# A change to a kernel

A Trainium2 kernel in raw Bass. Each change is traced through the code before it is run; then its result is given, and at the end why.

## The inputs

From the reference program:

~~~python
D_MODEL = 2048
BATCH = 1
SEQ = 256
DEPTH = 1
MEM_LEN = 256
HEAD_DIM = 128
DIFF_HEADS = 8
DIFF_HALF = HEAD_DIM // 2
DIFF_WIDTH = DIFF_HEADS * HEAD_DIM
MOBA_HEADS = 8
MOBA_WIDTH = MOBA_HEADS * HEAD_DIM
D_MIX = DIFF_WIDTH + MOBA_WIDTH
IN_COLS = 3 * DIFF_WIDTH + 3 * MOBA_WIDTH + D_MIX
MOBA_BLOCK = 256
MOBA_TOPK = 3
MOBA_Q_CHUNK = 32
DENSE_Q_BLOCK = 128
MEM_HEADS = 4
MEM_WIDTH = MEM_HEADS * HEAD_DIM
EPS = 1e-6
SPLITS = [DIFF_WIDTH, 2 * DIFF_WIDTH, 3 * DIFF_WIDTH,
          3 * DIFF_WIDTH + MOBA_WIDTH, 3 * DIFF_WIDTH + 2 * MOBA_WIDTH,
          3 * DIFF_WIDTH + 3 * MOBA_WIDTH]
kernel_name = "hybrid_diffattn_moba_gated_memxattn"
_drawn_inputs = setup_inputs
def setup_inputs(seed: int = 0) -> dict:
    key = jax.random.key(seed)
    ks = jax.random.split(key, 16)
    f32 = jnp.float32
    def w(k, shape, fan_in):
        return jax.random.normal(k, shape, f32) * fan_in ** -0.5
    def gain(k, shape):
        return 1.0 + 0.02 * jax.random.normal(k, shape, f32)
    return {
        "x": jax.random.normal(ks[0], (BATCH, SEQ, D_MODEL), f32),
        "mem": jax.random.normal(ks[1], (BATCH, MEM_LEN, D_MODEL), f32),
        "norm_mix_g": gain(ks[2], (DEPTH, D_MODEL)),
        "w_in": w(ks[3], (DEPTH, D_MODEL, IN_COLS), D_MODEL),
        "lambda_q1": 0.1 * jax.random.normal(ks[4], (DEPTH, DIFF_HALF), f32),
        "lambda_k1": 0.1 * jax.random.normal(ks[5], (DEPTH, DIFF_HALF), f32),
        "lambda_q2": 0.1 * jax.random.normal(ks[6], (DEPTH, DIFF_HALF), f32),
        "lambda_k2": 0.1 * jax.random.normal(ks[7], (DEPTH, DIFF_HALF), f32),
        "subln_g": gain(ks[8], (DEPTH, HEAD_DIM)),
        "w_out": w(ks[9], (DEPTH, D_MIX, D_MODEL), D_MIX),
        "norm_mem_g": gain(ks[10], (DEPTH, D_MODEL)),
        "mem_norm_g": gain(ks[11], (DEPTH, D_MODEL)),
        "w_q_mem": w(ks[12], (DEPTH, D_MODEL, MEM_WIDTH), D_MODEL),
        "w_kv_mem": w(ks[13], (DEPTH, D_MODEL, 2 * MEM_WIDTH), D_MODEL),
        "w_o_mem": w(ks[14], (DEPTH, MEM_WIDTH, D_MODEL), MEM_WIDTH),
        "final_g": gain(ks[15], (D_MODEL,)),
    }
def setup_inputs(seed=0):
    import zlib
    import numpy as np
    out = dict(_drawn_inputs(seed))
    spreads = {}
    factors = {'norm_mix_g': 4.109,
     'lambda_k1': 5.593,
     'lambda_q2': 5.852,
     'subln_g': 8.0,
     'norm_mem_g': 8.0,
     'mem_norm_g': 8.0,
     'final_g': 2.744}
    for name, (base, spread) in spreads.items():
        noise = np.random.default_rng([zlib.crc32(name.encode()), seed]).standard_normal(out[name].shape)
        drawn = base * np.exp(spread * noise) if base else spread * noise
        out[name] = __import__('jax').numpy.asarray(drawn.astype(out[name].dtype))
    for name, factor in factors.items():
        out[name] = (out[name] * factor).astype(out[name].dtype)
    return out
~~~

## The kernel

This version passes the check below. Parts that the changes do not touch are left out, as marked.

~~~python
from contextlib import ExitStack
import concourse.bass as bass
from concourse import mybir
F32 = mybir.dt.float32
F32R = mybir.dt.float32r
I32 = mybir.dt.int32
U16 = mybir.dt.uint16
ACT = mybir.ActivationFunctionType
ALU = mybir.AluOpType
AX = mybir.AxisListType
P = 128
SEQ = 256
DM = 2048
NT = SEQ // P
KO = DM // P
COLS = 512
GK = 4
NG = KO // GK
HEADS = 8
PAIRS = 2 * HEADS // 2
KIND_PAIRS = HEADS // 2
HALF_D = P // 2
PAIR_HALVES = 4 * NG
SPLITS = 4
RAW = 8
EPS = 1e-6
LAM_INIT = 0.2
MASKED = -3.0e38
DIFF_SCALE = float(HALF_D) ** -0.5
HEAD_SCALE = float(P) ** -0.5
RSQRT_SEED = float(0x5F3759DF)
RSQRT_STEPS = 10
class Kind:
    def __init__(self, name, maps, scale, first_pair):
        self.name, self.maps, self.scale, self.first_pair = name, maps, scale, first_pair
        self.diff = maps == 2
DIFF = Kind("diff", 2, DIFF_SCALE, 0)
MOBA = Kind("moba", 1, HEAD_SCALE, KIND_PAIRS)
TAIL = ([("out", 0, g) for g in range(3)] + [("out", 1, g) for g in range(3)]
# ... lines 40 to 45 left out
STREAM = [(what, n, g, hf) for what, n, g in TAIL for hf in range(2)] + [
    ("wo", n, 0, hf) for n in range(4) for hf in range(2)]
BLOCKS = (("x", 0, 4), ("x", 1, 6), ("x", 2, 4), ("x", 3, 6))
TURNS = (("mem", 0), ("mem", 1), ("mem", 2), ("mem", 3), ("x1", 0), ("x1", 1), ("x1", 2), ("x1", 3))
TURN_SPLIT = ((12, 13), (14, 15), (16, 17), (20, 21), (23, 24), (27, 28), (33, 34), (39, 39))
TURN_MERGE = (15, 18, 20, 26, 27, 31, 36, 42)
TURN_OUT = (19, 22, 25, 29, 30, 32, 40, 43)
KM_TURN = (44, 45)
WO_PIECES = (((0, 512, 2), (512, 512, 3), (1024, 512, 4), (1536, 512, 5)),
             ((0, 512, 0), (512, 512, 1), (1024, 512, 6), (1536, 256, 7), (1792, 256, 2)))
X_PARTS = ((0, 256), (256, 512), (512, 1024), (1024, 1536), (1536, 2048))
LAST_PIECE = (1, len(WO_PIECES[1]) - 1)
OUT_DVE = (slice(0, 256), slice(256, 768))
OUT_ACT = (slice(768, 1280), slice(1280, WO_PIECES[1][-1][0]))
OUT_LAST = slice(WO_PIECES[1][-1][0], DM)
WARM_UP = (5, 4, 2)
QK_TURN_AT = 1
Y_TURN_AT = 6
P_TURN_AT = (10, 11)
MEM_LOAD_AT = 14
class Slots:
    def __init__(self, values, y, yT_made, yT):
        self.values, self.y, self.yT_made, self.yT = values, y, yT_made, yT
        self.squares, self.chain, self.split = values + 2, y - 1, y + 2
WINDOW = Slots(6, 10, None, 15)
LAST = Slots(5, 8, 8, 11)
def done_at(what, n, g):
    return TAIL_HALF0 + 2 * (TAIL.index((what, n, g)) + 1)
def wait(engine, semaphore, value):
    if isinstance(value, int) and value <= 0:
        return
    engine.wait_ge(semaphore, value)
def program(nc, x, mem, norm_mix_g, w_in, lambda_q1, lambda_k1, lambda_q2, lambda_k2,
            subln_g, w_out, norm_mem_g, mem_norm_g, w_q_mem, w_kv_mem, w_o_mem, final_g, out):
    with ExitStack() as ctx:
        def sbuf(name, shape, dtype=F32):
            return ctx.enter_context(nc.sbuf_tensor(name, shape, dtype))
        def sem(name):
            return ctx.enter_context(nc.semaphore(name))
        w_raw = sbuf("w_raw", [P, RAW, GK // 2, COLS])
        w_hi = sbuf("w_hi", [P, SPLITS, GK // 2, COLS], F32R)
        w_lo = sbuf("w_lo", [P, SPLITS, GK // 2, COLS], F32R)
        aT = sbuf("aT", [P, KO, 2, SEQ], F32R)
        aT_hi, aT_lo = aT[:, :, 0, :], aT[:, :, 1, :]
        yT_hi = sbuf("yT_hi", [P, KO, SEQ], F32R)
        yT_lo = sbuf("yT_lo", [P, KO, SEQ], F32R)
        cT_hi = sbuf("cT_hi", [P, GK, SEQ], F32R)
        cT_lo = sbuf("cT_lo", [P, GK, SEQ], F32R)
# ... lines 94 to 102 left out
        pool = sbuf("pool", [P, 9 * COLS])
        ident = sbuf("ident", [P, P])
        dist = sbuf("dist", [P, SEQ])
        slopes = sbuf("slopes", [P, 2 * HEADS])
        mix_gain = sbuf("mix_gain", [KO, P])
        gains = sbuf("gains", [2 * KO + 1, P])
        gainsT = sbuf("gainsT", [P, 3 * KO + 1])
        small = sbuf("small", [P, 160])
        wo_hi = yT_hi[:, :, :].rearrange("p k s -> p (k s)").rearrange("p (h k n) -> p h k n", k=GK // 2, n=COLS)
# ... lines 112 to 166 left out
        def columns(start, *shape):
            return carve(small, start, *shape)
# ... lines 169 to 212 left out
        ps = ctx.enter_context(nc.psum_tensor("ps", [P, 8, COLS], F32))
        x_loaded = [sem(f"x_loaded{n}") for n in range(len(X_PARTS))]
        mem_loaded = sem("mem_loaded")
        mix_gain_loaded = sem("mix_gain_loaded")
        gains_loaded = sem("gains_loaded")
        warm_ready = sem("warm_ready")
        lam_loaded = sem("lam_loaded")
# ... lines 220 to 227 left out
        consts_ready = sem("consts_ready")
        gainsT_made = sem("gainsT_made")
        gainsT_ready = sem("gainsT_ready")
        block_made = sem("block_made")
        block_hi = sem("block_hi")
# ... lines 233 to 324 left out
        def qm_rows(g, hf):
            if g == 1:
                return kT_rows[:, 2 * hf:2 * hf + 2], (qT_hi, qT_lo)[hf], 0
            if g == 0:
                return cT_hi, cT_lo, 2 * hf
            return yT_hi, yT_lo, (g - 2) * GK + 2 * hf
        def merged_rows(b):
            source, n = TURNS[b]
            return mems[:, :, n * COLS:(n + 1) * COLS] if source == "mem" else block_planes[b % 2]
        def turn_operands(b, k):
            source, n = TURNS[b]
            rows_k = merged_rows(b)[:, :, k * P:(k + 1) * P]
            if source == "x1":
                his, los, at_k = qm_rows(n, k // 2)
                hi, lo = his[:, at_k + k % 2], los[:, at_k + k % 2]
            else:
                hi, lo = aT_hi[:, GK * n + k], aT_lo[:, GK * n + k]
            gain = {"x1": KO, "mem": 2 * KO}[source] + GK * n + k
            by_tile = "p (t q) -> p t q"
            return rows_k, hi.rearrange(by_tile, q=P), lo.rearrange(by_tile, q=P), gainsT[:, gain:gain + 1]
        block = ctx.enter_context(nc.Block())
        @block.sync
        def _(sp):
            SLABS = {("diff", 0): (0, 1), ("diff", 1): (2, 6), ("moba", 0): (3, 4), ("moba", 1): (5, 7)}
            def load_pair_half(kind, pair, local, n):
                wait(sp, lo_made, PAIR_HALVES * pair + n - RAW + 1)
                for part, slab in enumerate(SLABS[kind.name, n // (2 * NG)]):
                    sp.dma_start(w_raw[:, n % RAW, :, part * 2 * P:(part + 1) * 2 * P],
                                 in_slabs[n % (2 * NG)][:, :, slab, bass.ds(2 * P * local, 2 * P)]
                                 ).then_inc(half_loaded[n % RAW], 16)
            def load_x(n):
                a, b = X_PARTS[n]
                sp.dma_start(xs[:, :, a:b], x_tiles[:, :, a:b]).then_inc(x_loaded[n], 16)
            def turn_probabilities(a, u):
                sp.wait_ge(planes_ready, 2 * a + u + 1)
                sp.nop(nofuse=True)
                sp.dma_start_transpose(probT_planes[:, u].rearrange("p (i q) -> p i q", q=P), prob_planes[:, u]
                                       ).then_inc(planes_turned[u], 16)
            def turn_qk(a, t):
                sp.wait_ge(qk_planes_ready, 2 * a + t + 1)
                sp.nop(nofuse=True)
                sp.dma_start_transpose(qkT_planes[:, t].rearrange("p (i q) -> p i q", q=P), qk_planes[:, t]
                                       ).then_inc(qk_turned[t], 16)
            def turn_y(a):
                sp.wait_ge(y_planes_ready, a + 1)
                sp.nop(nofuse=True)
                sp.dma_start_transpose(yT_planes.rearrange("p t c -> p (t c)").rearrange("p (i q) -> p i q", q=P),
                                       y_planes.rearrange("p t c -> p (t c)")).then_inc(y_turned, 16)
            def turns(n, j, y_too=True):
                if n == QK_TURN_AT:
                    for t in range(NT):
                        turn_qk(j - 1, t)
                if n == Y_TURN_AT and y_too:
                    turn_y(j - 2)
                if n in P_TURN_AT:
                    turn_probabilities(j - 1, n - P_TURN_AT[0])
            load_x(0)
            for n in range(PAIR_HALVES):
                load_pair_half(DIFF, 0, 0, n)
                if n in (0, 1, 3, 5):
                    load_x((n + 1) // 2 + 1)
                if n == 5:
                    for row, vec in ((0, norm_mem_g), (KO, mem_norm_g)):
                        sp.dma_start(gains[row:row + KO, :], vec[0].rearrange("(k p) -> k p", p=P)
                                     ).then_inc(gains_loaded, 16)
                    sp.dma_start(gains[2 * KO:2 * KO + 1, :], subln_g).then_inc(gains_loaded, 16)
                if n == 6:
                    for i, vec in enumerate((lambda_q1, lambda_k1, lambda_q2, lambda_k2)):
                        sp.dma_start(lam_in[:, i], vec[0].partition_broadcast(P)).then_inc(lam_loaded, 16)
            for n in range(PAIR_HALVES):
                load_pair_half(DIFF, 1, 1, n)
                turns(n, 1, False)
            with sp.Fori(2, KIND_PAIRS) as j:
                for n in range(PAIR_HALVES):
                    load_pair_half(DIFF, j, j, n)
                    turns(n, j)
            with sp.Fori(KIND_PAIRS, PAIRS) as j:
                for n in range(PAIR_HALVES):
                    load_pair_half(MOBA, j, j - KIND_PAIRS, n)
                    turns(n, j)
            for i, (what, n, g, hf) in enumerate(STREAM):
                first_col = n * COLS + (COLS if what == "vm" else 0)
                sp.wait_ge(lo_made, TAIL_HALF0 + i - RAW + 1)
                for k in range(GK // 2):
                    sp.dma_start(w_raw[:, i % RAW, k], tail_groups[what][2 * g + hf][:, k, first_col:first_col + COLS]
                                 ).then_inc(half_loaded[i % RAW], 16)
                if i < PAIR_HALVES:
                    turns(i, PAIRS)
                for b in range(len(TURNS)):
                    for t in range(NT):
                        if i == TURN_SPLIT[b][t] + 9:
                            sp.wait_ge(turn_planes, NT * b + t + 1)
                            sp.dma_start_transpose(block_planesT[b % 2][:, t].bitcast(U16)
                                                   .rearrange("p (i q) -> p i q", q=P),
                                                   block_planes[b % 2][:, t].bitcast(U16)
                                                   ).then_inc(turn_landed[b % 2][t], 16)
                for t in range(NT):
                    if i == KM_TURN[t] + 9:
                        sp.wait_ge(km_planes_ready, t + 1)
                        sp.dma_start_transpose(km_planesT[:, t].bitcast(U16).rearrange("p (i q) -> p i q", q=P),
                                               km_planes[:, t].bitcast(U16)).then_inc(km_turned[t], 16)
                if i == MEM_LOAD_AT:
                    sp.wait_ge(probT_ready, 2 * PAIRS)
                    sp.dma_start(mems[:, :, :], mem_tiles).then_inc(mem_loaded, 16)
            sp.wait_ge(lo_made, TAIL_HALF0 + WO_HALF0 + 2)
            sp.dma_start(final_gs, final_g.partition_broadcast(P)).then_inc(final_g_loaded, 16)
            sp.wait_ge(out_ready[0], 1)
            sp.dma_start(out_tiles[:, 0, :], result[:, 0, :]).then_inc(out_stored, 16)
            for cols, engine, count in ((OUT_DVE[0], 0, 2), (OUT_ACT[0], 1, 1), (OUT_DVE[1], 0, 3),
                                        (OUT_ACT[1], 1, 2), (OUT_LAST, 0, 4)):
                sp.wait_ge(out_ready[engine], count)
                sp.dma_start(out_tiles[:, 1, cols], result[:, 1, cols]).then_inc(out_stored, 16)
            sp.wait_ge(out_stored, 16 * 6)
        CONSTS = 2 + 2 * HEADS
        @block.gpsimd
        def _(pool_e):
            pool_e.memset(ident[:, :], 0.0).then_inc(ident_ready, 1)
            pool_e.memset(warm, 0.0).then_inc(warm_ready, 1)
            pool_e.iota(dist[:, :], pattern=[[1, SEQ]], base=-P, channel_multiplier=-1,
                        allow_small_or_imprecise_dtypes=True).then_inc(consts_ready, 1)
            pool_e.wait_ge(ident_ready, 1)
            pool_e.affine_select(out=ident[:, :], in_=ident[:, :], compare_op=ALU.not_equal, fill=1.0,
                                 base=0, pattern=[[-1, P]], channel_multiplier=1).then_inc(ident_ready, 1)
            pool_e.wait_ge(consts_ready, 1)
            pool_e.affine_select(out=dist[:, :], in_=dist[:, :], compare_op=ALU.is_ge, fill=MASKED,
                                 base=P, pattern=[[-1, SEQ]], channel_multiplier=1).then_inc(consts_ready, 1)
            for h in range(HEADS):
                for kind in range(2):
                    pool_e.memset(slopes[:, kind * HEADS + h:kind * HEADS + h + 1],
                                  2.0 ** (-8.0 * (h + 1) / HEADS)).then_inc(consts_ready, 1)
        @block.tensor
        def _(pe):
            def half_group(half, slot, banks, hi, lo, k0, first, last):
                first_half = isinstance(half, int) and half == 0
                if first_half:
                    pe.wait_ge(first_lo, 1)
                else:
                    wait(pe, lo_made, half + 1)
                for k in range(GK // 2):
                    if first_half and k == 1:
                        pe.wait_ge(lo_made, 1)
                    for t in range(NT):
                        tok = slice(t * P, (t + 1) * P)
                        acc = ps[:, banks[t], :]
                        pe.matmul(acc, hi[:, k0 + k, tok], w_hi[:, slot, k], start=first and k == 0, stop=False)
                        pe.matmul(acc, hi[:, k0 + k, tok], w_lo[:, slot, k], start=False, stop=False)
                        m = pe.matmul(acc, lo[:, k0 + k, tok], w_hi[:, slot, k], start=False,
                                      stop=last and k == GK // 2 - 1)
                m.then_inc(half_done, 1)
            def keep_busy(count):
                with pe.Fori(0, count):
                    pe.matmul(ps[:, 2, 0:P], ident[:, :], ident[:, :], start=True, stop=True)
            def transpose_block(b):
                source, n, bank = BLOCKS[b]
                rows_of = {"x": xs, "mem": mems, "x1": xs}[source]
                before = [c for c in range(b) if BLOCKS[c][2] == bank]
                if source == "x" and n > 0:
                    pe.wait_ge(x_loaded[n + 1], 16)
                if source == "mem":
                    pe.wait_ge(mem_loaded, 16)
                if source == "x1":
                    pe.wait_ge(x1_ready, NT * (n + 1))
                if before:
                    pe.wait_ge(block_lo, 2 * (before[-1] + 1))
                for i in range(2):
                    if source == "x" and n == 0:
                        pe.wait_ge(x_loaded[i], 16)
                    for k in range(2):
                        for t in range(NT):
                            col = n * COLS + (2 * i + k) * P
                            m = pe.transpose(ps[:, bank + i, (k * NT + t) * P:(k * NT + t + 1) * P],
                                             rows_of[:, t, col:col + P], ident[:, :])
                    m.then_inc(block_made, 1)
                    if source == "x" and n == 0:
                        keep_busy(WARM_UP[1 + i])
            def attend_scores(n, a, kind):
                if n == 13:
                    pe.wait_ge(qkT_ready, 2 * a + 2)
                    wait(pe, y_ready, a)
                    for u in range(2):
                        parts = [slice(c * HALF_D, (c + 1) * HALF_D) if kind.diff else slice(0, P)
                                 for c in range(kind.maps)]
                        for lhs, rhs, first, last in ((qT_hi, 0, True, False), (qT_hi, 1, False, False),
                                                      (qT_lo, 0, False, True)):
                            for c, part in enumerate(parts):
                                pe.matmul(ps[:, 4 + 2 * u + c, 0:SEQ], lhs[part, u, P:SEQ], kT_parts[part, u, rhs],
                                          start=first, stop=last)
                        for c, part in enumerate(parts):
                            pe.matmul(ps[:, 4 + 2 * u + c, SEQ:2 * SEQ], qT_hi[part, u, 0:P],
                                      kT_parts[part, u, :, 0:P], start=True, stop=False)
                        for c, part in enumerate(parts):
                            m = pe.matmul(ps[:, 4 + 2 * u + c, SEQ + P:2 * SEQ], qT_lo[part, u, 0:P],
                                          kT_parts[part, u, 0, 0:P], start=False, stop=True)
                        m.then_inc(scores_made, 1)
            def attend_values(n, a, slots):
                if n == slots.values:
                    pe.wait_ge(v_ready, 2 * a + 2)
                    for u in range(2):
                        pe.wait_ge(probT_ready, 2 * a + u + 1)
                        head = slice(u * P, (u + 1) * P)
                        for t, i, kt in ((0, 2, 0), (1, 0, 0), (1, 1, 1)):
                            m = pe.matmul(ps[:, 4 + u, t * P:(t + 1) * P], probT[:, u, i], v_sb[:, kt, head],
                                          start=kt == 0, stop=kt == t)
                        m.then_inc(pv_made, 1)
                if n == slots.yT_made:
                    pe.wait_ge(y_ready, a + 1)
                    for u in range(2):
                        for t in range(NT):
                            m = pe.transpose(ps[:, 6, (u * NT + t) * P:(u * NT + t + 1) * P],
                                             y_sb[:, t, u * P:(u + 1) * P], ident[:, :])
                    m.then_inc(yT_made, 1)
            def pair_window(j, kind, first=False):
                for n in range(PAIR_HALVES):
                    within = n % (2 * NG)
                    if n == 0:
                        wait(pe, qk_planes_ready, 2 * j)
                    if n == PAIR_HALVES // 2:
                        if first:
                            pe.wait_ge(gainsT_ready, 3)
                        wait(pe, v_ready, 2 * j)
                    if first and n < PAIR_HALVES // 2:
                        pe.wait_ge(block_lo, n + 1)
                    half_group(PAIR_HALVES * j + n, n % SPLITS, (0, 1) if n < PAIR_HALVES // 2 else (2, 3),
                               aT_hi, aT_lo, within * (GK // 2), within == 0, within == 2 * NG - 1)
                    if first:
                        if n in (0, 2, 4):
                            transpose_block(1 + n // 2)
                        if n == 5:
                            pe.wait_ge(gains_loaded, 48)
                            pe.transpose(ps[:, 2, 0:2 * KO + 1], gains[:, :], ident[0:2 * KO + 1, 0:2 * KO + 1]
                                         ).then_inc(gainsT_made, 1)
                        if n == 9:
                            pe.wait_ge(r_rows_ready, 1)
                            for t in range(NT):
                                m = pe.transpose(ps[:, 6, t * P:(t + 1) * P], r_rows[:, t], ident[:, :])
                            m.then_inc(r_row_made, 1)
                    else:
                        attend_values(n, j - 1, WINDOW)
                    attend_scores(n, j, kind)
            pe.wait_ge(ident_ready, 2)
            keep_busy(WARM_UP[0])
            pe.wait_ge(mix_gain_loaded, 16)
            pe.transpose(ps[:, 3, 0:KO], mix_gain[:, :], ident[0:KO, 0:KO]).then_inc(gainsT_made, 1)
            transpose_block(0)
            pair_window(0, DIFF, True)
            with pe.Fori(1, KIND_PAIRS) as j:
                pair_window(j, DIFF)
            with pe.Fori(KIND_PAIRS, PAIRS) as j:
                pair_window(j, MOBA)
            banks_of = {("out", 0): (0, 1), ("out", 1): (2, 3), ("out", 2): (0, 1), ("out", 3): (2, 3),
                        ("qm", 0): (6, 7), ("km", 0): (4, 5), ("vm", 0): (2, 3)}
            operand = {"out": (yT_hi, yT_lo), "km": (aT_hi, aT_lo), "vm": (aT_hi, aT_lo)}
            for w, (what, n, g) in enumerate(TAIL):
                if (what, n, g) == ("out", 0, 0):
                    pe.wait_ge(qk_planes_ready, 2 * PAIRS)
                    pe.wait_ge(yT_ready, PAIRS - 1)
                if (what, n, g) == ("out", 1, 0):
                    pe.wait_ge(v_ready, 2 * PAIRS)
                if (what, n, g) == ("out", 2, 0):
                    pe.wait_ge(x1_ready, NT * 1)
                if (what, n, g) == ("out", 3, 0):
                    pe.wait_ge(x1_ready, NT * 2)
                if what == "km":
                    pe.wait_ge(turn_lo, 2 * (TURNS.index(("mem", g)) + 1))
                if what == "vm" and g == 0:
                    pe.wait_ge(x1_ready, NT * 4)
                if what == "qm":
                    pe.wait_ge(turn_lo, 2 * (TURNS.index(("x1", g)) + 1))
                for hf in range(2):
                    if (what, n, g, hf) == ("out", 0, 3, 1):
                        pe.wait_ge(yT_ready, PAIRS)
                    if what == "qm":
                        hi, lo, k0 = qm_rows(g, hf)
                    else:
                        hi, lo = operand[what]
                        k0 = g * GK + hf * (GK // 2)
                    half_group(TAIL_HALF0 + 2 * w + hf, (2 * w + hf) % SPLITS, banks_of[what, n], hi, lo, k0,
                               g == 0 and hf == 0, g == NG - 1 and hf == 1)
                    if 2 * w + hf <= 9:
                        attend_values(2 * w + hf, PAIRS - 1, LAST)
                if (what, n, g) == ("vm", 0, 0):
                    pe.wait_ge(qm_ready, NT)
                    pe.wait_ge(km_ready, NT)
                    for h in range(4):
                        for t in range(NT):
                            m = pe.transpose(ps[:, 4 + h // 2, ((h % 2) * NT + t) * P:((h % 2) * NT + t + 1) * P],
                                             qm_sb[:, t, h * P:(h + 1) * P], ident[:, :])
                        if h % 2:
                            m.then_inc(qmT_made, 1)
# ... lines 614 to 621 left out
                if what == "vm" and g >= 2:
                    t = g - 2
                    pe.wait_ge(pm_ready, t + 1)
                    for kb in range(2):
                        for h in range(4):
                            m = pe.transpose(ps[:, (6, 4)[t] + kb, h * P:(h + 1) * P],
                                             pm_sb[:, t, h, kb * P:(kb + 1) * P], ident[:, :])
                        m.then_inc(pmT_made, 1)
            def memory_output(t):
# ... lines 631 to 647 left out
                def split_rows(h):
                    half = 2 * (col // COLS) + h // 2
                    cols = slice(col % COLS, col % COLS + width)
                    if half < SPLITS:
                        return wo_hi[:, half, h % 2, cols], wo_lo[:, half, h % 2, cols]
                    return w_hi[:, half % SPLITS, h % 2, cols], w_lo[:, half % SPLITS, h % 2, cols]
# ... lines 654 to 672 left out
        def _(act):
# ... lines 674 to 686 left out
            def block_hi_bank(b, i):
                source, n, bank = BLOCKS[b]
                first_gain = {"x": 0, "x1": KO, "mem": 2 * KO}[source]
                act.wait_ge(block_made, 2 * b + i + 1)
                for k in (2 * i, 2 * i + 1):
                    into = cT_hi[:, k] if source == "x1" else aT_hi[:, GK * n + k]
                    gain = first_gain + GK * n + k
                    m = act.activation(into, ps[:, bank + i, (k % 2) * SEQ:(k % 2 + 1) * SEQ], ACT.Identity,
                                       scale=gainsT[:, gain:gain + 1])
                m.then_inc(block_hi, 1)
            def split_turn(b, t):
# ... lines 698 to 726 left out
            def chunk_b_out(a, t):
                gate = ps[:, 2 + t, 2 * P:4 * P]
                act.activation(sig_sb[:, t], gate, ACT.Exp, scale=neg_r_x[:, t:t + 1])
                act.activation(gate_sb[:, t], gate, ACT.Identity, scale=r_x[:, t:t + 1]).then_inc(gate_ready, 1)
                act.activation(v_sb[:, t], ps[:, 2 + t, 0:2 * P], ACT.Identity, scale=r_x[:, t:t + 1]
                               ).then_inc(v_ready, 1)
            def merge_probabilities(a):
                for u in range(2):
                    act.wait_ge(planes_turned[u], 16 * a + 16)
                    act.nop(nofuse=True)
                    act.activation(probT[:, u].rearrange("p i q -> p (i q)").bitcast(U16)
                                   .rearrange("p (c h) -> p h c", h=2),
                                   probT_planes[:, u].rearrange("p (h c) -> p h c", h=2), ACT.Copy
                                   ).then_inc(probT_ready, 1)
            def merge_qk(a, t):
                act.wait_ge(qk_turned[t], 16 * a + 16)
                act.nop(nofuse=True)
                act.activation(qkT_sb[:, :, t * P:(t + 1) * P].bitcast(U16)
                               .rearrange("p i (q h) -> p h i q", h=2),
                               qkT_planes[:, t].rearrange("p (h i q) -> p h i q", h=2, q=P), ACT.Copy
                               ).then_inc(qk_merged, 1)
            def merge_y(a):
                act.wait_ge(y_turned, 16 * a + 16)
                act.nop(nofuse=True)
                for t in range(NT):
                    act.activation(yT_sb[:, :, t * P:(t + 1) * P].bitcast(U16)
                                   .rearrange("p u (q h) -> p h u q", h=2),
                                   yT_planes[:, t].rearrange("p (h u q) -> p h u q", h=2, q=P), ACT.Copy
                                   ).then_inc(y_merged, 1)
            def alibi_pair(a):
                if isinstance(a, int) and a == 0:
                    act.wait_ge(consts_ready, CONSTS)
                wait(act, max_ready, 2 * a)
                for u in range(2):
                    act.activation(alibi[:, u], dist[:, :], ACT.Identity, scale=slopes[:, bass.ds(2 * a + u, 1)]
                                   ).then_inc(alibi_ready, 1)
            def attend_scores(n, a, kind):
                if n == 8:
                    act.wait_ge(half_done, PAIR_HALVES * a + PAIR_HALVES // 2)
                    for t in range(NT):
                        act.activation(qk_planes[:, t].rearrange("p (h c) -> p h c", h=2),
                                       ps[:, t, :].bitcast(U16).rearrange("p (c h) -> p h c", h=2), ACT.Copy
                                       ).then_inc(qk_planes_ready, 1)
                if n == 9:
                    alibi_pair(a)
                if n in (10, 11):
                    merge_qk(a, n - 10)
                if n == 12:
                    act.wait_ge(qk_merged, 2 * a + 2)
                    act.activation(qT_hi[:, :, :], qkT_sb[:, 0:2], ACT.Copy).then_inc(qkT_hi_ready, 1)
                    act.wait_ge(k_scaled, a + 1)
                    act.activation(kT_parts[:, :, 0, :], qkT_sb[:, 2:4], ACT.Copy).then_inc(qkT_hi_ready, 1)
                if n == 15:
                    exponentials(a, 0, kind)
# ... lines 781 to 784 left out
                        cols = slice(0, SEQ) if t == 1 else slice(SEQ, SEQ + P)
                        m = act.activation(prob_sb[:, u, c, cols], prob_sb[:, u, c, cols], ACT.Exp,
                                           bias=neg_max[:, u, t, c:c + 1], accum_out=exp_sum[:, c, u, t:t + 1])
                m.then_inc(exp_ready, 1)
            def attend_values(n, a, kind, slots):
                if n == 0:
                    exponentials(a, 1, kind)
                if n in (1, 2):
                    u = n - 1
                    if kind.diff:
                        act.wait_ge(attn_ready, 2 * (a - kind.first_pair) + u + 1)
                    else:
                        act.wait_ge(exp_ready, 2 * a + u + 1)
                    act.activation(prob_planes[:, u].rearrange("p (h c) -> p h c", h=2),
                                   prob_sb[:, u, 0, :].bitcast(U16).rearrange("p (c h) -> p h c", h=2), ACT.Copy
                                   ).then_inc(planes_ready, 1)
                if n in (2, 3):
                    if n == 2:
                        act.wait_ge(half_done, PAIR_HALVES * (a + 1))
                    chunk_b_out(a, n - 2)
                if n == 4:
                    merge_probabilities(a)
                if n == slots.squares and kind.diff:
                    for u in range(2):
                        act.wait_ge(pv_made, 2 * a + u + 1)
                        for t in range(NT):
                            m = act.activation(junk[:, (2 * u + t) * P:(2 * u + t + 1) * P],
                                               ps[:, 4 + u, t * P:(t + 1) * P],
                                               ACT.Square, accum_out=o_sq[:, u, t:t + 1])
                        m.then_inc(o_summed, 1)
                if n == slots.split and slots.yT_made is None:
                    act.wait_ge(y_ready, a + 1)
                    act.activation(y_planes.rearrange("p t (h c) -> p t h c", h=2),
                                   y_sb.bitcast(U16).rearrange("p t (c h) -> p t h c", h=2), ACT.Copy
                                   ).then_inc(y_planes_ready, 1)
                if n == slots.yT:
                    gain = sub_gain[:, 0:1] if kind.diff else 1.0
                    yT = yT_sb
                    if slots.yT_made is None:
                        merge_y(a)
                        act.wait_ge(y_merged, 2 * a + 2)
                    else:
                        act.wait_ge(yT_made, 1)
                        yT = ps[:, 6, :].rearrange("p (u s) -> p u s", s=SEQ)
                    act.activation(yT_hi[:, bass.ds(2 * a, 2), :], yT, ACT.Identity, scale=gain
                                   ).then_inc(yT_hi_ready, 1)
            def pair_window(j, before, kind):
                for n in range(PAIR_HALVES):
                    split_hi(PAIR_HALVES * j + n + 2, n + 2, 2 * j)
                    attend_values(n, j - 1, before, WINDOW)
                    attend_scores(n, j, kind)
            act.dma_start(mix_gain[:, :], norm_mix_g[0].rearrange("(k p) -> k p", p=P)).then_inc(mix_gain_loaded, 16)
            act.wait_ge(warm_ready, 1)
            act.activation(warm, warm, ACT.Exp).then_inc(warm_ready, 1)
            act.wait_ge(gainsT_ready, 1)
            block_hi_bank(0, 0)
            split_hi(0, 0, 0)
            block_hi_bank(0, 1)
            split_hi(1, 1, 0)
            block_hi_bank(1, 0)
            split_hi(2, 2, 0)
            block_hi_bank(1, 1)
            for n in range(PAIR_HALVES):
                if n in (3, 4, 5, 6):
                    block_hi_bank((n + 1) // 2, (n + 1) % 2)
                if n > 0:
                    split_hi(n + 2, n + 2, 0)
                if n == 4:
                    for part_loaded in x_loaded:
                        act.wait_ge(part_loaded, 16)
                if n in (4, 5):
                    act.activation(junk_row, xs[:, n - 4, :], ACT.Square,
                                   accum_out=x_sq[:, n - 4:n - 3]).then_inc(x_summed, 1)
                    act.wait_ge(x_summed, n - 3)
                if n == 10:
                    act.wait_ge(lam_dots, 2)
                    act.activation(lam_exp, lam_dot, ACT.Exp).then_inc(lam_exps, 1)
                attend_scores(n, 0, DIFF)
            act.wait_ge(r_x_ready, 1)
            with act.Fori(1, KIND_PAIRS) as j:
                pair_window(j, DIFF, DIFF)
            pair_window(KIND_PAIRS, DIFF, MOBA)
            with act.Fori(KIND_PAIRS + 1, PAIRS) as j:
                pair_window(j, MOBA, MOBA)
            for i in range(2 * len(TAIL)):
                split_hi(TAIL_HALF0 + i + 2, i + 2, 2 * PAIRS, True)
                if i <= LAST.yT:
                    attend_values(i, PAIRS - 1, MOBA, LAST)
                for b in range(len(TURNS)):
                    for t in range(NT):
                        if i == TURN_SPLIT[b][t]:
                            split_turn(b, t)
                    if i == TURN_OUT[b]:
                        turn_out_hi(b)
                if i in KM_TURN:
                    t = i - KM_TURN[0]
                    act.wait_ge(km_ready, NT)
                    act.wait_ge(turn_lo, 2 * len(TURNS))
                    act.activation(km_planes[:, t].bitcast(U16).rearrange("p (h c) -> p h c", h=2),
                                   km_sb[:, t].bitcast(U16).rearrange("p (c h) -> p h c", h=2), ACT.Copy
                                   ).then_inc(km_planes_ready, 1)
                if i in (31, 35, 36, 41):
                    n = {31: 0, 35: 1, 36: 2, 41: 3}[i]
                    act.wait_ge(x1_ready, NT * (n + 1))
                    for t in range(NT):
# ... lines 890 to 956 left out
        def _(dve):
            def split_lo(half, i, tail=False):
                over_yT = tail and i in range(WO_HALF0, WO_HALF0 + SPLITS)
                hi = wo_hi[:, i - WO_HALF0] if over_yT else w_hi[:, i % SPLITS]
                lo = wo_lo[:, i - WO_HALF0] if over_yT else w_lo[:, i % SPLITS]
                if isinstance(half, int) and half == 0:
                    dve.wait_ge(first_hi, 1)
                    dve.tensor_tensor(lo[:, 0], w_raw[:, 0, 0], hi[:, 0].bitcast(F32), ALU.subtract
                                      ).then_inc(first_lo, 1)
                    dve.wait_ge(hi_made, 1)
                    dve.tensor_tensor(lo[:, 1], w_raw[:, 0, 1], hi[:, 1].bitcast(F32), ALU.subtract
                                      ).then_inc(lo_made, 1)
                    return
                dve.wait_ge(hi_made, half + 1)
                dve.tensor_tensor(lo, w_raw[:, i % RAW], hi.bitcast(F32), ALU.subtract).then_inc(lo_made, 1)
            def block_lo_bank(b, i):
                source, n, bank = BLOCKS[b]
                first_gain = {"x": 0, "x1": KO, "mem": 2 * KO}[source]
                dve.wait_ge(block_hi, 2 * b + i + 1)
                for k in (2 * i, 2 * i + 1):
# ... lines 977 to 979 left out
                    m = dve.scalar_tensor_tensor(lo, ps[:, bank + i, (k % 2) * SEQ:(k % 2 + 1) * SEQ],
                                                 gainsT[:, gain:gain + 1], hi.bitcast(F32),
                                                 ALU.mult, ALU.subtract)
                m.then_inc(block_lo, 1)
            def merge_turn(b):
                for t in range(NT):
                    dve.wait_ge(turn_landed[b % 2][t], 16 * (b // 2 + 1))
                    dve.tensor_copy(merged_rows(b)[:, t].bitcast(U16).rearrange("p (k q h) -> p h k q", q=P, h=2),
                                    block_planesT[b % 2][:, t].bitcast(U16)
                                    .rearrange("p (h k q) -> p h k q", h=2, q=P)).then_inc(turn_merged, 1)
# ... lines 990 to 1018 left out
            def attend_scores(n, a, kind):
                local = a - kind.first_pair
                if n == 12:
                    dve.wait_ge(qk_merged, 2 * a + 2)
                    dve.tensor_tensor(qkT_sb[:, 2:4], qkT_sb[:, 2:4],
                                      r_row[:, :].unsqueeze(1).to_broadcast([P, 2, SEQ]), ALU.mult
                                      ).then_inc(k_scaled, 1)
                    for i, (hi, lo) in enumerate(((qT_hi[:, :, :], qT_lo[:, :, :]),
                                                  (kT_parts[:, :, 0, :], kT_parts[:, :, 1, :]))):
                        dve.wait_ge(qkT_hi_ready, 2 * a + i + 1)
                        dve.tensor_tensor(lo, qkT_sb[:, 2 * i:2 * i + 2], hi.bitcast(F32), ALU.subtract
                                          ).then_inc(qkT_ready, 1)
                if n in (14, 15):
                    u = n - 14
                    r = r_q[kind.name]
                    dve.wait_ge(scores_made, 2 * a + u + 1)
                    dve.wait_ge(alibi_ready, 2 * a + u + 1)
                    banks = ps[:, 4 + 2 * u:4 + 2 * u + kind.maps, :]
                    tile0 = prob_sb[:, u, 0:kind.maps, SEQ:SEQ + P]
                    for t, cols, d in ((0, slice(SEQ, SEQ + P), slice(P, SEQ)), (1, slice(0, SEQ), slice(0, SEQ))):
                        bias = alibi[:, u, d].unsqueeze(1).to_broadcast([P, kind.maps, cols.stop - cols.start])
                        dve.scalar_tensor_tensor(prob_sb[:, u, 0:kind.maps, cols], banks[:, :, cols], r[:, t:t + 1],
                                                 bias, ALU.mult, ALU.add).then_inc(logits_ready, 1)
                    dve.wait_ge(logits_ready, 6 * a + 3 * u + 1)
                    dve.scalar_tensor_tensor(tile0, banks[:, :, SEQ + P:2 * SEQ], r[:, 0:1], tile0,
                                             ALU.mult, ALU.add).then_inc(logits_ready, 1)
                    for i, (t, cols) in enumerate(((1, slice(0, SEQ)), (0, slice(SEQ, SEQ + P)))):
                        dve.wait_ge(logits_ready, 6 * a + 3 * u + i + 2)
                        m = dve.tensor_reduce(neg_max[:, u, t, 0:kind.maps], prob_sb[:, u, 0:kind.maps, cols],
                                              axis=AX.X, op=ALU.max, negate=True)
                    m.then_inc(max_ready, 1)
            def attend_values(n, a, kind, slots):
                local = a - kind.first_pair
                if n in (0, 1) and kind.diff:
                    u = n
                    dve.wait_ge(exp_ready, 2 * a + u + 1)
                    dve.reciprocal(inv_sum1[:, u], exp_sum[:, 1, u]).then_inc(mix_steps, 1)
                    dve.wait_ge(mix_steps, 4 * local + 2 * u + 1)
                    dve.scalar_tensor_tensor(mix[:, u], inv_sum1[:, u], neg_lam[:, 0:1], exp_sum[:, 0, u],
                                             ALU.mult, ALU.mult).then_inc(mix_steps, 1)
                    dve.wait_ge(mix_steps, 4 * local + 2 * u + 2)
                    for t, cols in ((1, slice(0, SEQ)), (0, slice(SEQ, SEQ + P))):
                        m = dve.scalar_tensor_tensor(prob_sb[:, u, 0, cols], prob_sb[:, u, 1, cols],
                                                     mix[:, u, t:t + 1], prob_sb[:, u, 0, cols],
                                                     ALU.mult, ALU.add)
                    m.then_inc(attn_ready, 1)
                if n in (4, 5, 6, 7):
                    silu_piece(a, n - 4)
                if n == slots.chain:
                    steps = y_steps[kind.name]
                    if kind.diff:
                        done = local * (5 + RSQRT_STEPS)
                        dve.wait_ge(o_summed, 2 * local + 2)
                        dve.reciprocal(inv_sum0, exp_sum[:, 0]).then_inc(steps, 1)
                        dve.wait_ge(steps, done + 1)
                        dve.tensor_tensor(inv_sq, inv_sum0, inv_sum0, ALU.mult).then_inc(steps, 1)
                        dve.wait_ge(steps, done + 2)
                        dve.scalar_tensor_tensor(o_ms, o_sq, 1.0 / P, inv_sq, ALU.mult, ALU.mult
                                                 ).then_inc(steps, 1)
                        dve.wait_ge(steps, done + 3)
                        dve.tensor_scalar(o_ms, o_ms, EPS, None, ALU.add).then_inc(steps, 1)
                        dve.wait_ge(steps, done + 4)
                        flat = "p u t -> p (u t)"
                        rsqrt(r_o.rearrange(flat), o_ms.rearrange(flat), newton, steps, done + 4)
                        dve.tensor_tensor(y_scale, r_o, inv_sum0, ALU.mult).then_inc(steps, 1)
                        dve.wait_ge(steps, done + 5 + RSQRT_STEPS)
                    else:
                        dve.reciprocal(y_scale, exp_sum[:, 0]).then_inc(steps, 1)
                        dve.wait_ge(steps, local + 1)
                if n == slots.y:
                    dve.wait_ge(pv_made, 2 * a + 2)
                    dve.wait_ge(silu_steps, 12 * a + 12)
                    for u in range(2):
                        for t in range(NT):
                            head = slice(u * P, (u + 1) * P)
                            m = dve.scalar_tensor_tensor(y_sb[:, t, head], ps[:, 4 + u, t * P:(t + 1) * P],
                                                         y_scale[:, u, t:t + 1], gate_sb[:, t, head],
                                                         ALU.mult, ALU.mult)
                    m.then_inc(y_ready, 1)
                if n == slots.yT:
                    gain = sub_gain[:, 0:1] if kind.diff else 1.0
                    yT = yT_sb if slots.yT_made is None else ps[:, 6, :].rearrange("p (u s) -> p u s", s=SEQ)
                    hi = yT_hi[:, bass.ds(2 * a, 2), :]
                    lo = yT_lo[:, bass.ds(2 * a, 2), :]
                    dve.wait_ge(yT_hi_ready, a + 1)
                    dve.scalar_tensor_tensor(lo, yT, gain, hi.bitcast(F32), ALU.mult, ALU.subtract
                                             ).then_inc(yT_ready, 1)
            def pair_window(j, before, kind):
                for n in range(PAIR_HALVES):
                    split_lo(PAIR_HALVES * j + n + 2, n + 2)
                    attend_values(n, j - 1, before, WINDOW)
                    attend_scores(n, j, kind)
            def row_rms(sums, ms, r, steps, extra):
                dve.tensor_scalar(ms, sums, 1.0 / DM, EPS, ALU.mult, ALU.add).then_inc(steps, 1)
                dve.wait_ge(steps, extra + 1)
                rsqrt(r, ms, newton[:, 0:NT], steps, extra + 1)
            dve.wait_ge(gainsT_made, 1)
            dve.tensor_copy(gainsT[:, 0:KO], ps[:, 3, 0:KO]).then_inc(gainsT_ready, 1)
            dve.wait_ge(gainsT_ready, 1)
            block_lo_bank(0, 0)
            split_lo(0, 0)
            block_lo_bank(0, 1)
            split_lo(1, 1)
            block_lo_bank(1, 0)
            split_lo(2, 2)
            block_lo_bank(1, 1)
            for n in range(PAIR_HALVES):
                if n in (3, 4, 5, 6):
                    block_lo_bank((n + 1) // 2, (n + 1) % 2)
                if n > 0:
                    split_lo(n + 2, n + 2)
                if n == 6:
                    dve.wait_ge(gainsT_made, 2)
                    dve.tensor_copy(gainsT[:, KO:3 * KO + 1], ps[:, 2, 0:2 * KO + 1]).then_inc(gainsT_ready, 1)
                    dve.wait_ge(gainsT_ready, 2)
                    dve.tensor_scalar(sub_gain, gainsT[:, 3 * KO:3 * KO + 1], 1.0 - LAM_INIT, None, ALU.mult
                                      ).then_inc(gainsT_ready, 1)
                if n == 6:
                    dve.wait_ge(x_summed, NT)
                    row_rms(x_sq, x_ms, r_x, r_x_steps, 0)
                    dve.tensor_copy(r_rows, r_x.unsqueeze(2).to_broadcast([P, NT, P])).then_inc(r_rows_ready, 1)
                    for kind in (DIFF, MOBA):
                        dve.tensor_scalar(r_q[kind.name], r_x, kind.scale, None, ALU.mult).then_inc(r_q_ready, 1)
                    dve.tensor_scalar(neg_r_x, r_x, -1.0, None, ALU.mult).then_inc(r_x_ready, 1)
                if n == 10:
                    dve.wait_ge(r_row_made, 1)
                    dve.tensor_copy(r_row[:, :], ps[:, 6, 0:SEQ]).then_inc(r_row_ready, 1)
                    dve.wait_ge(r_row_ready, 1)
                if n == 9:
                    dve.wait_ge(lam_loaded, 64)
                    for i in range(2):
                        dve.tensor_tensor(lam_prod[:, i], lam_in[:, 2 * i], lam_in[:, 2 * i + 1], ALU.mult
                                          ).then_inc(lam_steps, 1)
                    for i in range(2):
                        dve.wait_ge(lam_steps, i + 1)
                        dve.tensor_reduce(lam_dot[:, i:i + 1], lam_prod[:, i], axis=AX.X, op=ALU.add
                                          ).then_inc(lam_dots, 1)
                if n == 11:
                    dve.wait_ge(lam_exps, 1)
                    dve.tensor_tensor(neg_lam, lam_exp[:, 1:2], lam_exp[:, 0:1], ALU.subtract).then_inc(lam_ready, 1)
                    dve.wait_ge(lam_ready, 1)
                    dve.tensor_scalar(neg_lam, neg_lam, -LAM_INIT, None, ALU.add).then_inc(lam_ready, 1)
                    dve.wait_ge(lam_ready, 2)
                    dve.wait_ge(r_q_ready, 2)
                attend_scores(n, 0, DIFF)
            with dve.Fori(1, KIND_PAIRS) as j:
                pair_window(j, DIFF, DIFF)
            pair_window(KIND_PAIRS, DIFF, MOBA)
            with dve.Fori(KIND_PAIRS + 1, PAIRS) as j:
                pair_window(j, MOBA, MOBA)
            for i in range(2 * len(TAIL)):
                split_lo(TAIL_HALF0 + i + 2, i + 2, True)
                if i <= LAST.yT:
                    attend_values(i, PAIRS - 1, MOBA, LAST)
                for b in range(len(TURNS)):
                    if i == TURN_MERGE[b]:
                        merge_turn(b)
                    if i == TURN_OUT[b]:
                        turn_out_lo(b)
                if i in (14, 16, 24, 38):
                    n = {14: 0, 16: 1, 24: 2, 38: 3}[i]
                    dve.wait_ge(half_done, done_at("out", n, 3))
                    for t in range(NT):
                        cols = slice(n * COLS, (n + 1) * COLS)
                        dve.tensor_tensor(xs[:, t, cols], xs[:, t, cols], ps[:, 2 * (n % 2) + t, :], ALU.add
                                          ).then_inc(x1_ready, 1)
# ... lines 1185 to 1294 left out
_INS = ["x", "mem", "norm_mix_g", "w_in", "lambda_q1", "lambda_k1", "lambda_q2", "lambda_k2",
        "subln_g", "w_out", "norm_mem_g", "mem_norm_g", "w_q_mem", "w_kv_mem", "w_o_mem", "final_g"]
def kernel(**inputs):
    import numpy as np
# ... lines 1299 to 1302 left out
    for name in _INS:
        a = np.ascontiguousarray(inputs[name])
        arrays[f"in_{name}"] = a
        args.append(nc.dram_tensor(f"in_{name}", a.shape, mybir.dt.from_np(a.dtype), kind="ExternalInput").ap())
    out = nc.dram_tensor("out", (1, SEQ, DM), F32, kind="ExternalOutput").ap()
# ... lines 1308 to 1311 left out
~~~

## The check

Each version is built for the chip and then run in the instruction-level simulator with its race detector on. The run must end, and the outputs must be finite and agree with the reference within bounds. A version can fail by a data race, a semaphore race, a deadlock, NaN or inf, wrong values, a read of memory that it has not written, or a refusal by the build. The simulator fills memory that was never written with NaN and refuses most reads of bytes that still belong to an earlier tile. The race detector takes semaphore waits and drains, with what follows from them, as order. Queue order serves between TensorE's matmuls and transposes, except in the row-tile case below; on another engine it does not order a compute instruction's write after an earlier compute instruction's read, whatever the distance. It also counts as data races, when nothing orders them, two engines on one PSUM bank and 32-partition quadrant, reads included; two matmuls from different row tiles of one tiling mode into one bank and quadrant; and two Pool instructions in which different Q7 cores both read or both write the same 16 partitions, the cores being counted from each operand's start partition. A wait on an engine's compute instruction covers its earlier compute instructions. Most reads of SBUF or PSUM bytes last written under another tensor's name are refused, padding included.

## Change 1, to the kernel above

~~~diff
--- before.py
+++ after.py
@@ -383,11 +383,6 @@
                 load_pair_half(DIFF, 0, 0, n)
                 if n in (0, 1, 3, 5):
                     load_x((n + 1) // 2 + 1)
-                if n == 5:
-                    for row, vec in ((0, norm_mem_g), (KO, mem_norm_g)):
-                        sp.dma_start(gains[row:row + KO, :], vec[0].rearrange("(k p) -> k p", p=P)
-                                     ).then_inc(gains_loaded, 16)
-                    sp.dma_start(gains[2 * KO:2 * KO + 1, :], subln_g).then_inc(gains_loaded, 16)
                 if n == 6:
                     for i, vec in enumerate((lambda_q1, lambda_k1, lambda_q2, lambda_k2)):
                         sp.dma_start(lam_in[:, i], vec[0].partition_broadcast(P)).then_inc(lam_loaded, 16)
@@ -474,6 +469,10 @@
             def keep_busy(count):
                 with pe.Fori(0, count):
                     pe.matmul(ps[:, 2, 0:P], ident[:, :], ident[:, :], start=True, stop=True)
+            def transpose_gains():
+                pe.wait_ge(gains_loaded, 48)
+                pe.transpose(ps[:, 3, KO:3 * KO + 1], gains[:, :], ident[0:2 * KO + 1, 0:2 * KO + 1]
+                             ).then_inc(gainsT_made, 1)
             def transpose_block(b):
                 source, n, bank = BLOCKS[b]
                 rows_of = {"x": xs, "mem": mems, "x1": xs}[source]
@@ -497,6 +496,8 @@
                     m.then_inc(block_made, 1)
                     if source == "x" and n == 0:
                         keep_busy(WARM_UP[1 + i])
+                        if i == 0:
+                            transpose_gains()
             def attend_scores(n, a, kind):
                 if n == 13:
                     pe.wait_ge(qkT_ready, 2 * a + 2)
@@ -549,10 +550,6 @@
                     if first:
                         if n in (0, 2, 4):
                             transpose_block(1 + n // 2)
-                        if n == 5:
-                            pe.wait_ge(gains_loaded, 48)
-                            pe.transpose(ps[:, 2, 0:2 * KO + 1], gains[:, :], ident[0:2 * KO + 1, 0:2 * KO + 1]
-                                         ).then_inc(gainsT_made, 1)
                         if n == 9:
                             pe.wait_ge(r_rows_ready, 1)
                             for t in range(NT):
@@ -834,6 +831,9 @@
                     attend_values(n, j - 1, before, WINDOW)
                     attend_scores(n, j, kind)
             act.dma_start(mix_gain[:, :], norm_mix_g[0].rearrange("(k p) -> k p", p=P)).then_inc(mix_gain_loaded, 16)
+            for row, vec in ((0, norm_mem_g), (KO, mem_norm_g)):
+                act.dma_start(gains[row:row + KO, :], vec[0].rearrange("(k p) -> k p", p=P)).then_inc(gains_loaded, 16)
+            act.dma_start(gains[2 * KO:2 * KO + 1, :], subln_g).then_inc(gains_loaded, 16)
             act.wait_ge(warm_ready, 1)
             act.activation(warm, warm, ACT.Exp).then_inc(warm_ready, 1)
             act.wait_ge(gainsT_ready, 1)
@@ -1129,7 +1129,7 @@
                     split_lo(n + 2, n + 2)
                 if n == 6:
                     dve.wait_ge(gainsT_made, 2)
-                    dve.tensor_copy(gainsT[:, KO:3 * KO + 1], ps[:, 2, 0:2 * KO + 1]).then_inc(gainsT_ready, 1)
+                    dve.tensor_copy(gainsT[:, KO:3 * KO + 1], ps[:, 3, KO:3 * KO + 1]).then_inc(gainsT_ready, 1)
                     dve.wait_ge(gainsT_ready, 2)
                     dve.tensor_scalar(sub_gain, gainsT[:, 3 * KO:3 * KO + 1], 1.0 - LAM_INIT, None, ALU.mult
                                       ).then_inc(gainsT_ready, 1)
~~~

### Trace

1. Diff inventory.
- Hunk 1, sync queue: the three `gains` loads at n == 5 are removed. They touch SBUF `gains` rows 0:33 and `gains_loaded`.
- Hunk 2, tensor queue: new `transpose_gains`. It waits for `gains_loaded` 48, reads `gains` and `ident[0:33, 0:33]`, writes `ps[:, 3, 16:49]` and increments `gainsT_made`.
- Hunk 3: it is called in `transpose_block(0)` after `keep_busy(WARM_UP[1])`, for i == 0 only.
- Hunk 4: the old transpose into `ps[:, 2, 0:33]` at window n == 5 is removed.
- Hunk 5, scalar queue: the same three loads now follow the `mix_gain` load.
- Hunk 6, vector queue: the copy into `gainsT[:, 16:49]` now reads `ps[:, 3, 16:49]`.

2. Loads (hunks 1 and 5). Can the three DMAs on one semaphore be miscounted? Each one adds 16, and the only wait is `pe.wait_ge(gains_loaded, 48)`, which is the sum of all three. The Trainium skill's page "DMA: Bandwidth & Descriptors" says that only the full count means every byte has landed, and 48 is the full count. The row ranges are 0:16, 16:32 and 32:33, so all 33 rows are written and none overlap. `mix_gain` has its own tensor and its own `mix_gain_loaded`. The issue precedes every wait on the scalar queue, so nothing holds it back. This place closes on the 48.

3. Is a circular wait possible? The tensor engine now blocks at `gains_loaded` 48 between `block_made` 1 and `block_made` 2. The loads need only the scalar queue's first four instructions, all issued before `act.wait_ge(warm_ready, 1)` and `act.wait_ge(gainsT_ready, 1)`. The second of those is met by the vector copy that waits for `gainsT_made` 1, which comes from the `mix_gain` transpose, already issued. No cycle forms.

4. Values of `gainsT_made`. Increment 1 is the `mix_gain` transpose and increment 2 is `transpose_gains`; both are tensor instructions in program order. The first vector wait is for 1 and the n == 6 wait is for 2. The value 1 can be reached only through the earlier transpose, since matmuls complete in order. There is no mixed producer, so the semaphore itself is sound.

5. Operand shapes. `gains[:, :]` is [33, 128] with identity [33, 33], giving [128, 33]. Columns 16:49 are 33 wide and fit the 512 columns of bank 3. Source and destination of the vector copy are both 33 wide, and `gainsT` is 49 wide. `ident` is final after `pe.wait_ge(ident_ready, 2)`, ahead of all of this. The operands start at partition 0. The shapes are legal.

6. Does the new write damage columns 0:16 of bank 3? The first transpose put the mix gains there. The Trainium skill's page "PSUM — Partial Sum Buffer" says a starting matmul clears only the has_written bits of the bank, not the data, and nothing accumulates in these columns. The values of 0:16 survive, so a wrong value through the bits is ruled out.

7. Who else is in bank 3 at that time? The tensor queue at the start runs as follows:
- wait `ident_ready` 2;
- `keep_busy(5)` into bank 2;
- wait `mix_gain_loaded` 16;
- transpose into `ps[:, 3, 0:KO]`, `gainsT_made` becomes 1;
- `transpose_block(0)`: BLOCKS[0] = ("x", 0, 4), `before` is empty, so no `block_lo` wait;
- i = 0: `pe.wait_ge(x_loaded[0], 16)`, four transposes into bank 4, `block_made` becomes 1;
- `keep_busy(4)` into bank 2;
- wait `gains_loaded` 48, then the transpose writes `ps[:, 3, 16:49]` on partitions 0 to 127.
The vector queue at the start runs as follows:
- `dve.wait_ge(gainsT_made, 1)`;
- `dve.tensor_copy(gainsT[:, 0:KO], ps[:, 3, 0:KO]).then_inc(gainsT_ready, 1)`, a read of bank 3 on partitions 0 to 127.
So bank 3 is touched by both engines in all four quadrants, at disjoint columns.

8. Is the vector read ordered before the tensor write? An order would need a tensor wait that follows `gainsT_ready` 1.
- `x_loaded[0]` is incremented by `load_x(0)`, the first instruction of the sync queue, which waits for nothing.
- `gains_loaded` comes from scalar-queue DMAs issued before that queue's `gainsT_ready` wait.
- `mix_gain_loaded` and `ident_ready` come from DMA and Pool, before the read can even start.
- The first tensor wait on vector work is `pe.wait_ge(block_lo, 2)` or `pe.wait_ge(first_lo, 1)`, at the head of `pair_window(0, ...)`, after all of `transpose_block(0)`. The `gainsT_ready` 3 wait stands at n == 8.
None of the waits in front of the new transpose descends from the copy. In the other direction, the copy waits only for `gainsT_made` 1, which precedes the new transpose. Neither order is established.

9. Do disjoint columns rescue it? The check counts two engines on one bank and 32-partition quadrant. The PSUM page likewise says a tensor write against a vector read collides at disjoint columns of a bank. The time spent in `keep_busy(4)` and the x transposes is not a semaphore edge. The pair is therefore an unordered bank conflict.

10. Was the old place different? Formerly the second transpose went to bank 2 at n == 5, behind `pe.wait_ge(block_lo, n + 1)`. The earlier read in bank 3 shared no bank with it, and the next tensor write to bank 3 stood behind `gainsT_ready` 3. The move puts a second writer into bank 3 before any such wait.

11. Remaining places. The second copy reads `ps[:, 3, 16:49]` after `gainsT_made` 2. The next tensor write to bank 3 is the half_group at n == 8, after `pe.wait_ge(gainsT_ready, 3)`, and the third increment follows the copy on the vector queue. That pair is ordered. Bank 2, now free of gains, receives `keep_busy` and the later half groups on the tensor queue. The interior of `block_lo_bank` is partly left out, but its printed reads are of banks 4 to 7 and come after the copy. `split_hi` is left out, and `half_done` is not waited on here by the tensor engine.

12. Weighing. Loads, counts, shapes, bits and later reuse all hold. The one fault is the write of `ps[:, 3, KO:3 * KO + 1]` against the vector read of `ps[:, 3, 0:KO]`. It exists on every schedule as a missing edge, at the very start of the kernel. The forecast is a data race reported on PSUM bank 3, with no other failure met before it.

Verdict before the run: it fails with a data race (chance of passing: 4 in 100).

### Result

The version failed with a data race.

~~~text
PsumBankConflict: PSUM bank conflict (core 0): PE WRITE(ps) and the earlier DVE READ(ps) both use PSUM bank 3, partitions 0-31, and nothing orders them: the earlier instruction is DVE instruction #1 and engine PE is only synchronized with DVE instructions through #0.
Prior Instruction I-3735 : DVE TensorCopy wait:S[gainsT_made]>=1 out=[dt.float32@gainsT_set:[[49, 128], [1, 16]]] in=[dt.float32@ps_set+1536:[[4096, 128], [1, 16]]]  update:S[gainsT_ready]++1
Current Instruction I-957 :  PE Matmult wait:S[gains_loaded]>=48 out=[dt.float32@ps_set+1552:[[4096, 128], [1, 33]]] in=[dt.float32@ident_set:[[128, 33], [1, 33]], dt.float32@gains_set:[[128, 33], [1, 128]]] start_tensor_calc=True stop_tensor_calc=True is_transpose=True tile_size=(64, 128) tile_position=(0, 0)  update:S[gainsT_made]++1
~~~

## Trying a fix

Steps 7 and 8 found this fault. DVE instruction #1 is the copy of `ps[:, 3, 0:KO]`; the PE write at `ps_set+1552` waits only for `gains_loaded`. A repair must put a tensor wait for `gainsT_ready` 1 before that write.

~~~diff
--- before.py
+++ after.py
@@ -471,4 +471,5 @@
                     pe.matmul(ps[:, 2, 0:P], ident[:, :], ident[:, :], start=True, stop=True)
             def transpose_gains():
+                pe.wait_ge(gainsT_ready, 1)
                 pe.wait_ge(gains_loaded, 48)
                 pe.transpose(ps[:, 3, KO:3 * KO + 1], gains[:, :], ident[0:2 * KO + 1, 0:2 * KO + 1]
~~~

The copy raises `gainsT_ready` to 1 on completion, so its bank 3 read precedes the new transpose. No cycle forms: the copy needs only `gainsT_made` 1, issued earlier by the tensor queue. Increment 2 of `gainsT_ready` needs `gainsT_made` 2, so it comes after this wait. The second copy stays ordered by `gainsT_made` 2 and `gainsT_ready` 3. The remaining risk is a fault hidden behind the first, perhaps in a left-out line; it looks small. Chance of passing: 94 in 100.

The patched version passed the check.

The run confirms that the added `pe.wait_ge(gainsT_ready, 1)` cures the fault in the simulator; the patched version was not run on a chip. The early loads and transpose stay. The tensor queue now waits for the first copy before the second four x transposes of `transpose_block(0)`.

The cause says "A repair must put a tensor wait for `gainsT_ready` 1". That is too strong: a wait for `block_lo` 1 would also follow the copy, so the wait chosen is one repair and not the only one.

## Why change 1 failed

The check's text and the Trainium skill's page "PSUM — Partial Sum Buffer" give the deciding rule: two engines on one bank and quadrant conflict, even at disjoint columns. Before the change, the next tensor write to bank 3 came after `pe.wait_ge(gainsT_ready, 3)`.

On a chip, by that page, accesses that overlap in time would raise `PSUM_COLLISION`, and the reader may get wrong data. How often they would overlap is not run.

The trace in hindsight. The forecast was right. Step 8 decided it: no tensor wait before the new transpose descends from the copy. Step 9 applied the bank rule to disjoint columns.

One detail in step 8 is wrong: "The first tensor wait on vector work is `pe.wait_ge(block_lo, 2)` or `pe.wait_ge(first_lo, 1)`". At n = 0 the line `pe.wait_ge(block_lo, n + 1)` waits for 1 and comes first. The value 2 is first waited for at n = 1, by the same line, and again in `transpose_block(2)`, through `2 * (before[-1] + 1)`. The conclusion stands, since this wait also comes after all of `transpose_block(0)`.

Step 11 touches the partly unseen `block_lo_bank`, but the verdict does not rest on it. The pass of the patched version agrees with steps 2 to 6 in the simulator.

To carry over. When a TensorE write is moved into a PSUM bank and 32-partition quadrant that another engine reads, find an order for each such read: a wait ahead of the write that follows the read, or a wait ahead of the read that covers the write. Separate columns do not replace it.
